# A change to a kernel

A Trainium2 kernel in Tile. Each change is traced through the code before it is run; then its result is given, and at the end why.

## The inputs

From the reference program:

~~~python
D_MODEL = 2048
BATCH = 1
SEQ = 128
DEPTH = 1
DEC_BATCH = 1
DEC_SEQ = 512
PAST_LEN = 256
GRID_W = 64
S5_WIDTH = D_MODEL // 2
S5_GROUP = 16
S5_GROUPS = S5_WIDTH // S5_GROUP
S5_STATE = 64
DT_MIN = 0.001
DT_MAX = 0.1
SC_WIDTH = D_MODEL // 4
SC_K = 3
CF_WIDTH = D_MODEL // 4
CF_K = 31
N_BRANCH = 3
SPLITS = (S5_WIDTH, S5_WIDTH + SC_WIDTH, S5_WIDTH + 2 * SC_WIDTH, S5_WIDTH + 3 * SC_WIDTH,
          S5_WIDTH + 3 * SC_WIDTH + 2 * CF_WIDTH)
IN_COLS = SPLITS[-1] + N_BRANCH * D_MODEL
N_KEYS = 128
N_EXPERTS = N_KEYS * N_KEYS
PEER_HEADS = 8
PEER_TOPK = 16
PEER_QDIM = 256
PEER_CHUNK = 128
ALPHA = (2 * DEPTH) ** 0.25
BETA = (8 * DEPTH) ** -0.25
LN_EPS = 1e-6
kernel_name = "hybrid_s5_conv_peer_diffusion_step"
_first_inputs = setup_inputs
_narrow_inputs = setup_inputs
~~~

The reference program's inputs, by name, type and shape:

~~~text
x_prompt: float32 [1, 128, 2048]
x_sample: float32 [1, 512, 2048]
state_ssm: float32 [1, 1, 2, 64, 64, 2]
c: float32 [1, 2048]
c_ctx: float32 [2048]
w_mod: float32 [1, 2048, 12288]
b_mod: float32 [1, 12288]
w_in: float32 [1, 2048, 9728]
s5_lam_re: float32 [1, 2, 64, 64]
s5_lam_im: float32 [1, 2, 64, 64]
s5_log_dt: float32 [1, 2, 64]
s5_b_re: float32 [1, 2, 64, 64, 16]
s5_b_im: float32 [1, 2, 64, 64, 16]
s5_c_re: float32 [1, 2, 64, 16, 64]
s5_c_im: float32 [1, 2, 64, 16, 64]
s5_d: float32 [1, 1024]
s5_w_glu: float32 [1, 1024, 1024]
sc_conv_w: float32 [1, 3, 512]
sc_conv_b: float32 [1, 512]
cf_conv_w: float32 [1, 31, 512]
cf_conv_b: float32 [1, 512]
cf_ln_g: float32 [1, 512]
cf_ln_b: float32 [1, 512]
w_pa: float32 [1, 1024, 2048]
w_pb: float32 [1, 512, 2048]
w_pc: float32 [1, 512, 2048]
w_o: float32 [1, 2048, 2048]
ln1_g: float32 [1, 2048]
ln1_b: float32 [1, 2048]
peer_w_q: float32 [1, 2048, 2048]
peer_k1: float32 [1, 128, 128]
peer_k2: float32 [1, 128, 128]
peer_u: float32 [1, 16384, 2048]
peer_v: float32 [1, 16384, 2048]
ln2_g: float32 [1, 2048]
ln2_b: float32 [1, 2048]
~~~

## The kernel

This version passes the check below. Parts that the changes do not touch are left out, as marked.

~~~python
import math
import numpy as np
import concourse.bass as bass
import concourse.tile as tile
from concourse import mybir
F32 = mybir.dt.float32
F32R = mybir.dt.float32r
I32 = mybir.dt.int32
U32 = mybir.dt.uint32
AF = mybir.ActivationFunctionType
ALU = mybir.AluOpType
AX = mybir.AxisListType
PSUM = bass.MemoryType.PSUM
DRAM = bass.MemoryType.DRAM
D = 2048
KT = 16
NT = 640
NP = 128
NL = 512
ALPHA = 2.0 ** 0.25
EPS = 1e-6
NSLOT = 80
C_ID, C_IOTA, C_LOW, C_UP, C_ONES = 0, 128, 256, 384, 512
C_N = 640
VERBOSE = False
def consts():
    c = np.zeros((128, C_N), np.float32)
    r = np.arange(128)
    c[:, C_ID:C_ID + 128] = np.eye(128)
    c[:, C_IOTA:C_IOTA + 128] = r[None]
    c[:, C_LOW:C_LOW + 128] = (r[:, None] // 16) < (r[None] // 16)
    c[:, C_UP:C_UP + 128] = (r[:, None] // 16) > (r[None] // 16)
    c[:, C_ONES:C_ONES + 128] = 1.0 / 512
    return c
def grid_pos():
    f = np.float32
    t = np.arange(NL)
    r = (t // 64).astype(f)
    col = (t % 64).astype(f)
    nf = D // 4
    freq = (f(1.0) / np.power(f(10000.0), np.arange(nf, dtype=f) / f(nf))).astype(f)
    ar = r[:, None] * freq
    ac = col[:, None] * freq
    return np.concatenate([np.sin(ar), np.cos(ar), np.sin(ac), np.cos(ac)], -1).astype(f)
def pos_parts(p):
    tab = np.zeros((128, 1024), np.float32)
    tab[:8] = p[::64, :1024]
    tab[64:] = p[:64, 1024:]
    t = np.arange(NL)
    oh = np.zeros((128, NL), np.float32)
    oh[t // 64, t] = 1.0
    oh[64 + t % 64, t] = 1.0
    return tab, oh
def layout(i):
    A = lambda x: np.ascontiguousarray(x)
# ... lines 56 to 66 left out
    def colmajor(w, kt):
        k, c = w.shape
        w = w.reshape(k // (128 * kt), kt, 128, c // 128, 128)
        return A(w.transpose(3, 0, 2, 1, 4))
# ... lines 71 to 74 left out
    o["wq"] = colmajor(n["peer_w_q"][0], 8)
    o["wo"] = A(n["w_o"][0].reshape(8, 2, 128, 4, 512).transpose(3, 0, 2, 1, 4))
    st = lambda x: x.transpose(0, 2, 1).reshape(128, 64)
    h0 = n["state_ssm"][0, 0]
    o["s5p"] = A(np.stack([
        st(n["s5_lam_re"][0]), st(n["s5_lam_im"][0]),
        st(np.broadcast_to(n["s5_log_dt"][0][:, :, None], (2, 64, 64))),
        st(h0[..., 0]), st(h0[..., 1])], 1))
    sb = lambda x: x.transpose(0, 2, 1, 3).reshape(128, 64, 16)
    o["s5b"] = A(np.stack([sb(n["s5_b_re"][0]), sb(n["s5_b_im"][0])], 1))
    sc = lambda x: x.transpose(0, 3, 1, 2).reshape(128, 64, 16)
    o["s5c"] = A(np.stack([sc(n["s5_c_re"][0]), sc(n["s5_c_im"][0])], 1))
    o["s5d"] = A(np.tile(n["s5_d"][0].reshape(64, 16).T, (8, 1)))
    o["scw"] = A(np.concatenate([n["sc_conv_w"][0], n["sc_conv_b"]], 0).reshape(4, 4, 128).transpose(2, 1, 0))
    cf = np.concatenate([n["cf_conv_w"][0], n["cf_conv_b"], n["cf_ln_g"], n["cf_ln_b"]], 0)
    o["cfw"] = A(cf.reshape(34, 4, 128).transpose(2, 1, 0))
    o["lnr"] = A(np.concatenate([n["ln1_g"], n["ln1_b"], n["ln2_g"], n["ln2_b"]], 0))
    o["k12"] = A(np.stack([n["peer_k1"][0].T, n["peer_k2"][0].T], 1))
    o["pu"] = A(n["peer_u"][0])
    o["pv"] = A(n["peer_v"][0])
    o["put"] = A(n["peer_u"][0].reshape(128, 128, 2, 8, 128).transpose(0, 2, 4, 3, 1))
    return o
UPS = (2, 2, 1, 0)
OHB, LAG, POOLS = (2, 3), 1, ()
STEPS = ((2, "b0"), (5, "b1"), (8, "t0"), (10, "b2"), (13, "t1"), (16, "b3"), (19, "t2"), (22, "b4"), (25, "t3"), (28, "t4"),
         (29, "p"), (31, "q0"), (39, "q1"), (57, "q2"))
def START(block, turn, params, part):
    f = dict(b=block, t=turn, p=params, q=part)
    return [(n, [(f[x[0]], [int(y) for y in x[1:]])]) for n, x in STEPS]
class Quarters(list):
    def __getitem__(self, i):
        p, kt, c = i
        return list.__getitem__(self, kt // 4)[p, kt % 4, c]
class Kern:
    def __init__(self, nc, tc, I, O):
        self.nc, self.tc, self.I, self.O = nc, tc, I, O
        self.raw_bufs, self.hl_bufs, self.fill = 2, 3, None
    def dump(self, name, ap):
        if name in self.O:
            self.nc.sync.dma_start(self.O[name], ap)
    def pool(self, name, side="left", space=None):
        kw = dict(space=space) if space is not None else dict(side=side, reuse_waits="tile")
        if space is PSUM:
            kw["reuse_waits"] = "tile"
        return self.tc.alloc_tile_pool(name=name, bufs=1, **kw)
    def close(self, *pools):
        for p in pools:
            p.release()
            if VERBOSE:
                p.print_usage()
    def setup(self):
        nc = self.nc
        self.dr = self.pool("dr", space=DRAM)
        self.cp = self.pool("const")
        self.wp = self.pool("stream")
        self.c = self.cp.tile([128, C_N], F32, name="cst")
        nc.sync.dma_start(self.c, self.I["cst"])
        self.ident = self.c[:, C_ID:C_ID + 128]
        self.iota = self.c[:, C_IOTA:C_IOTA + 128]
    def piece(self, src, shape, eng=None, rp=None, hl=None):
        nc = self.nc
        if not rp:
            raw = self.wp.tile([128] + shape, F32, name="wr", tag="wr", bufs=self.raw_bufs)
        else:
            raw = rp[0].tile([128] + shape, F32, name="wrx", tag="wrx", bufs=rp[1])
        nc.sync.dma_start(raw, src)
        h, l = hl or (self.wp.tile([128] + shape, F32R, name=n, tag=n, bufs=self.hl_bufs) for n in ("wh", "wl"))
        nc.scalar.copy(h, raw)
        (eng or nc.vector).tensor_sub(l, raw, h.bitcast(F32))
        return h, l
    def split(self, h, l, src):
        self.nc.scalar.copy(h, src)
        self.nc.vector.tensor_sub(l, src, h.bitcast(F32))
    def mod_init(self, lp, zp):
        nc = self.nc
        self.modc = self.cp.tile([128, 6, KT, 2], F32, name="modc")
        self.modr = self.dr.tile([2, 6, D], F32, name="modr")
        ct = lp.tile([128, KT, 2], F32, name="ct")
        nc.sync.dma_start(ct, self.I["cT"])
        sg = self.cs32 = self.mp.tile([128, KT, 2], F32, name="sg")
        nc.scalar.activation(sg, ct, AF.Sigmoid)
        nc.vector.tensor_mul(sg, sg, ct)
        self.cs = self.mp.tile([128, KT, 128], F32R, name="cs")
        z = zp.tile([128, KT, 128], F32, name="z", tag="xr", bufs=3)
# ... lines 159 to 162 left out
    def mod_chunk(self, n, ps, rp=None, tag="m", tb=4):
        nc = self.nc
        v, q = divmod(n, 4)
        acc = ps.tile([128, 512], F32, name="b", tag=tag, bufs=tb)
        for kp in range(8):
            if rp and kp in (1, 2, 4, 5, 6):
                raw = rp[0].tile([128, 2, 512], F32, name="wrx", tag="wrx", bufs=rp[1])
# ... lines 170 to 176 left out
            for k in range(2):
                for i, w in enumerate((h, l)):
                    nc.tensor.matmul(acc, self.cs[:, kp * 2 + k, :], w[:, k, :], start=kp + k + i == 0,
                                     stop=kp + k + i == 9)
            yield
        bm = self.mp.tile([2, 512], F32, name="bm", bufs=1)
        nc.sync.dma_start(bm, self.I["bmod"][:, n * 512:(n + 1) * 512])
        lo = self.mp.tile([2, 512], F32, name="ml", bufs=1)
        nc.scalar.copy(lo, acc[32:34])
        nc.vector.tensor_add(bm, bm, lo)
        m = self.mp.tile([2, 512], F32, name="m2", bufs=1)
        nc.vector.tensor_add(m, acc[:2], bm)
        yield
        pc = ps.tile([128, 4, 2], F32, name="b", tag=tag, bufs=tb)
        for j in range(4):
            nc.tensor.matmul(pc[:, j, :], m[:, j * 128:(j + 1) * 128], self.ident[:2, :2], start=True, stop=True)
        one = 1.0 if v in (1, 4) else 0.0
        nc.vector.tensor_scalar(self.modc[:, v, q * 4:(q + 1) * 4, :], pc, one, None, op0=ALU.add)
# ... lines 195 to 198 left out
    def late_mod(self, ps):
        for n in range(8, 24):
            yield from self.mod_chunk(n, ps)
    def rstd(self, pool, var, shape, name):
        nc = self.nc
        nb = 2 if shape[1] == 1 else 1
        v = pool.tile(shape, F32, name=name + "v", tag=name + "v", bufs=nb)
        y = pool.tile(shape, F32, name=name + "y", tag=name + "y", bufs=nb)
        t = pool.tile(shape, F32, name=name + "t", tag=name + "t", bufs=nb)
# ... lines 208 to 215 left out
    def ln_stats(self, pool, x):
        nc = self.nc
        st = pool.tile([128, 4, 6], F32, name="bst", tag="bst", bufs=2)
        for j in range(4):
            nc.vector.bn_stats(st[:, j, :], x[:, j * 512:(j + 1) * 512])
        mv = pool.tile([128, 2], F32, name="bmv", tag="bmv", bufs=2)
        nc.vector.bn_aggr(mv, st)
        return mv[:, 0:1], self.rstd(pool, mv[:, 1:2], [128, 1], "rs")
    def ln_rows(self, pool, x, out):
        m, r = self.ln_stats(pool, x)
        self.nc.vector.tensor_scalar(out, x, m, r, op0=ALU.subtract, op1=ALU.mult)
    def x_rows(self, pool, b, x):
        nc = self.nc
        nc.sync.dma_start(x, self.I["x"][b * 128:(b + 1) * 128])
        for j in range(4 if b else 0):
            s = slice(j * 512, j * 512 + 512)
            p = pool.tile([128, 512], F32, name="xp", tag="xp", bufs=1)
            nc.sync.dma_start(p, self.I["pos"][(b - 1) * 128:b * 128, s])
            nc.gpsimd.tensor_add(x[:, s], x[:, s], p)
    def modulate_T(self, pool, ps, xn, seq, v, h, l, t0, tag, tb):
        nc = self.nc
        for k4 in range(4):
            pt = ps.tile([128, 4, 128], F32, name="tp", tag=tag, bufs=tb)
# ... lines 239 to 241 left out
            m = pool.tile([128, 4, 128], F32, name="mm", tag="t4", bufs=2)
# ... lines 243 to 251 left out
    def start(self):
        nc = self.nc
        self.setup()
        self.mp = self.pool("mod")
        self.pp = self.pool("poles", side="right")
        self.xT = self.pool("xT")
        slot = lambda j, name, dt=F32R: self.xT.tile([128, 4, NT], dt, name=name, tag="x%d" % j, bufs=1)
        raw = [slot(q, "xn", F32) for q in range(4)]
        self.xh, self.xl = Quarters(), Quarters()
        self.g_d = self.dr.tile([48, 128, NT], F32, name="g_d")
# ... lines 262 to 265 left out
        ps = self.ps = self.pool("ps1", space=PSUM)
        tab = lp.tile([128, 1024], F32, name="ptab")
        oh = lp.tile([128, NL], F32, name="poh")
        def load(b):
            x = lp.tile([128, D], F32, name="xr", tag="xr", bufs=3)
            nc.gpsimd.dma_start(x, self.I["x"][b * 128:(b + 1) * 128])
            if b == 0:
                nc.gpsimd.dma_start(tab, self.I["ptab"])
                nc.gpsimd.dma_start(oh, self.I["poh"])
            return x
        def block(b):
            x, t = X[b], slice(b * 128 - 128, b * 128)
            for j in range(4 if b else 0):
                s = slice(j * 512, j * 512 + 512)
                k = slice(0, 8) if j < 2 else slice(64, 128)
                p = ps.tile([128, 512], F32, name="p", tag="m", bufs=4)
                nc.tensor.matmul(p, oh[k, t], tab[k, j % 2 * 512:j % 2 * 512 + 512], start=True, stop=True)
                nc.vector.tensor_add(x[:, s], x[:, s], p)
            self.ln_rows(lp, x, x)
        def turn(b):
            for k4 in range(4):
                p = ps.tile([128, 4, 128], F32, name="p", tag="m", bufs=4)
                for k in range(4):
                    kt = k4 * 4 + k
                    nc.tensor.transpose(p[:, k, :], X[b][:, kt * 128:(kt + 1) * 128], self.ident)
                nc.scalar.copy(raw[k4][:, :, b * 128:b * 128 + 128], p)
            if b < 2:
                X.append(load(b + 3))
        def quarter(q):
            T = []
            for k in range(4):
                kt = q * 4 + k
                if k % 2 == 0:
                    T.append(lp.tile([128, D], F32, name="mm", tag="xr", bufs=3)[:, :2 * NT]
# ... lines 300 to 311 left out
        X = [load(b) for b in range(3)]
        def params():
            self.s5_params(tp)
            self.close(tp)
            self.gtp = self.pool("gates")
            self.early = Early(self, ps)
        def part(q):
            quarter(q)
            self.early.products(q)
# ... lines 321 to 337 left out
    def exp_acc(self, P, out, x, n, tag):
        nc = self.nc
        v = nc.vector
        t = lambda nm, dt=F32: P.tile([128, n], dt, name=tag + nm)
        k, r, q = t("k"), t("r"), t("q")
        ki = t("i", I32)
        M = 12582912.0
# ... lines 345 to 357 left out
    def cmul(self, P, out, a, b, shape, tag, eng=None):
        e = eng or self.nc.vector
        t1 = P.tile(shape, F32, name=tag + "1", tag=tag + "1", bufs=1)
        t2 = P.tile(shape, F32, name=tag + "2", tag=tag + "2", bufs=1)
        e.tensor_mul(t1, a[0], b[0])
        e.tensor_mul(t2, a[1], b[1])
        e.tensor_sub(out[0], t1, t2)
        t1 = P.tile(shape, F32, name=tag + "1", tag=tag + "1", bufs=1)
        t2 = P.tile(shape, F32, name=tag + "2", tag=tag + "2", bufs=1)
        e.tensor_mul(t1, a[0], b[1])
        e.tensor_mul(t2, a[1], b[0])
        e.tensor_add(out[1], t1, t2)
    def s5_params(self, P):
        nc = self.nc
        v = nc.vector
        prm = P.tile([128, 5, 64], F32, name="prm")
        nc.sync.dma_start(prm, self.I["s5p"])
        self.dcol = self.pp.tile([128, 64], F32, name="dcol")
        nc.sync.dma_start(self.dcol, self.I["s5d"])
        lr, li = prm[:, 0], prm[:, 1]
        dt = P.tile([128, 64], F32, name="dt")
        self.exp_acc(P, dt, prm[:, 2], 64, "ea")
        x2 = P.tile([128, 2, 64], F32, name="x2")
        ang = P.tile([128, 64], F32, name="ang")
# ... lines 382 to 385 left out
        mag = P.tile([128, 2, 64], F32, name="mag")
        f = lambda t: t.rearrange("p a b -> p (a b)")
        self.exp_acc(P, f(mag), f(x2), 128, "eb")
        M = 12582912.0
        sc = P.tile([128, 2, 64], F32, name="sc")
        k = P.tile([128, 2, 64], F32, name="sk")
# ... lines 392 to 405 left out
        PW = P.tile([128, 16, 2, 64], F32, name="PW")
# ... lines 407 to 418 left out
        for lo, n in ((1, 4), (5, 3)):
            self.cmul(P, [PW[:, lo + 8:lo + 8 + n, r] for r in range(2)], [PW[:, lo + 4:lo + 4 + n, r] for r in range(2)],
                      [bc(4, n, r) for r in range(2)], [128, n, 64], "cq")
        den = P.tile([128, 64], F32, name="den")
        t = P.tile([128, 64], F32, name="zt")
        am = P.tile([128, 64], F32, name="am")
        Z = self.pp.tile([128, 2, 64], F32, name="Z")
# ... lines 426 to 431 left out
        u = P.tile([128, 64], F32, name="zu")
# ... lines 433 to 441 left out
        self.A8 = self.mp.tile([128, 2, 2, 64], F32, name="A8")
# ... lines 443 to 445 left out
        self.A3 = self.mp.tile([128, 2, 64], F32, name="A3")
        v.tensor_copy(self.A3, PW[:, 7])
        self.TI = self.mp.tile([128, 2, 64], F32, name="TI")
        self.cmul(P, (self.TI[:, 0], self.TI[:, 1]), e(5), (prm[:, 3], prm[:, 4]), [128, 64], "cp")
        self.PB = self.pp.tile([128, 2, 64, 8], F32, name="PB")
        self.PC = self.pp.tile([128, 2, 64, 8], F32, name="PC")
        for s in range(8):
            for lo, ex in ((0, (4 - s, s - 4)), (64, (s - 3, 3 - s))):
                for T, x in zip((self.PB, self.PC), ex):
                    nc.gpsimd.tensor_copy(T[lo:lo + 64, :, :, s], PW[lo:lo + 64, x + 4])
        self.BxT_d = self.dr.tile([16, 128, 4, 2, 128], F32, name="BxT_d")
        self.Cx_d = self.dr.tile([16, 128, 2, 4, 128], F32, name="Cx_d")
        self.K_d = self.dr.tile([16, 128, 4, 128], F32, name="K_d")
    def s5_tables(self, P, ps, j):
        nc = self.nc
        e = nc.vector
        g0 = j * 4
        B = P.tile([128, 2, 4, 16], F32, name="tB", bufs=2)
        nc.sync.dma_start(B, self.I["s5b"][:, :, g0:g0 + 4, :])
        C = P.tile([128, 2, 4, 16], F32, name="tC", bufs=2)
        nc.sync.dma_start(C, self.I["s5c"][:, :, g0:g0 + 4, :])
        Cn = P.tile([128, 2, 4, 16], F32, name="tCn", bufs=1)
        e.tensor_scalar(Cn, C, -1.0, None, op0=ALU.mult)
        zb = [self.Z[:, r, g0:g0 + 4][:, :, None].to_broadcast([128, 4, 16]) for r in range(2)]
        Bb = P.tile([128, 2, 4, 16], F32, name="tBb", bufs=2)
        self.cmul(P, (Bb[:, 0], Bb[:, 1]), zb, (B[:, 0], B[:, 1]), [128, 4, 16], "cb", e)
        sh = [128, 4, 8, 16]
        pw = lambda T: [T[:, r, g0:g0 + 4, :][:, :, :, None].to_broadcast(sh) for r in range(2)]
        ch = lambda T: [T[:, r][:, :, None, :].to_broadcast(sh) for r in range(2)]
        def build(T, W, N, name):
            o = P.tile([128, 2] + sh[1:], F32, name=name, tag=name, bufs=1)
            p, w, wi = pw(T), ch(W), ch(N)
            t1 = P.tile(sh, F32, name="tt1", tag="tt1", bufs=1)
            t2 = P.tile(sh, F32, name="tt2", tag="tt2", bufs=1)
            e.tensor_mul(t1, p[0], w[0])
            e.tensor_mul(t2, p[1], w[1])
            e.tensor_sub(o[:, 0], t1, t2)
            t1 = P.tile(sh, F32, name="tt1", tag="tt1", bufs=1)
            t2 = P.tile(sh, F32, name="tt2", tag="tt2", bufs=1)
            e.tensor_mul(t1, p[0], wi[1])
            e.tensor_mul(t2, p[1], wi[0])
            e.tensor_add(o[:, 1], t1, t2)
            return o.rearrange("p r g s c -> p r g (s c)")
        Bx = build(self.PB, Bb, Bb, "tBx")
        Cx = build(self.PC, C, Cn, "tCx")
        kf = ps.tile([128, 4, 128], F32, name="m", tag="m", bufs=4)
        kb = ps.tile([128, 4, 128], F32, name="m", tag="m", bufs=4)
        for g in range(4):
            for k, lo in ((kf, 0), (kb, 64)):
                for r in range(2):
                    nc.tensor.matmul(k[:, g, :], Bx[lo:lo + 64, r, g, :], Cx[lo:lo + 64, r, g, :],
                                     start=r == 0, stop=r == 1)
        ks = P.tile([128, 4, 128], F32, name="tks", tag="tt2", bufs=1)
        nc.scalar.copy(ks, kf)
        K = P.tile([128, 4, 128], F32, name="tK", bufs=2)
        nc.vector.tensor_add(K, kb, ks)
        mk = lambda c: self.c[:, c:c + 128].bitcast(U32)[:, None, :].to_broadcast([128, 4, 128])
        nc.vector.copy_predicated(K, mk(C_LOW), ks)
        nc.vector.copy_predicated(K, mk(C_UP), kb)
        for g in range(4):
            nc.vector.scalar_tensor_tensor(K[:, g, :], self.ident, self.dcol[:, g0 + g:g0 + g + 1], K[:, g, :],
                                           op0=ALU.mult, op1=ALU.add)
        nc.scalar.dma_start(self.K_d[j], K)
        bt = P.tile([128, 4, 2, 128], F32, name="tbt", bufs=1)
        for r in range(2):
            p = ps.tile([128, 4, 128], F32, name="m", tag="m", bufs=4)
            for g in range(4):
                nc.tensor.transpose(p[:, g, :], Bx[:, r, g, :], self.ident)
            nc.scalar.copy(bt[:, :, r, :], p)
        nc.scalar.dma_start(self.BxT_d[j], bt)
        nc.scalar.dma_start(self.Cx_d[j], Cx)
    def proj_cols(self, ct, ps):
        acc = [ps.tile([128, 320], F32, name="a", tag="a", bufs=4) for _ in range(2)]
        hl = [self.piece(self.I["win"][ct, kh], [8, 128], None, kh and self.more) for kh in range(2)]
        self.mm_T(acc, hl, self.xh, self.xl, [(0, 320), (320, 320)], 8, self.fill)
        return acc
    def mm_T(self, acc, hl, xh, xl, cols, kpp, fill=None):
        nc = self.nc
        nk = len(hl) * kpp
        for kt in range(nk):
            h, l = hl[kt // kpp]
            h, l = h[:, kt % kpp, :], l[:, kt % kpp, :]
            for w, x, i in ((h, xh, 0), (h, xl, 1), (l, xh, 2)):
                for a, (c0, n) in zip(acc, cols):
                    nc.tensor.matmul(a, w, x[:, kt, c0:c0 + n], start=kt == 0 and i == 0, stop=kt == nk - 1 and i == 2)
            if fill and kt % 4 == 3:
                next(fill, None)
    def evac(self, out, acc, fn=AF.Copy):
        for j, a in enumerate(acc):
            self.nc.scalar.activation(out[:, j * 320:(j + 1) * 320], a, fn)
    def padded(self, P, pad, name, bufs=1):
        t = P.tile([128, NT + 45], F32, name=name, tag=name, bufs=bufs)[:, :NT + 3 * pad]
        for o in (0, pad + NP, 2 * pad + NT):
            self.nc.gpsimd.memset(t[:, o:o + pad], 0.0)
        return t, (t[:, pad:pad + NP], t[:, 2 * pad + NP:2 * pad + NT])
    def conv(self, P, t, pad, taps, w, bias, name, eng):
        n = NT + pad
        o = P.tile([128, NT + 15], F32, name=name, tag=name, bufs=1)[:, :n]
        eng.tensor_scalar(o, t[:, 0:n], w[:, 0:1], bias, op0=ALU.mult, op1=ALU.add)
        for k in range(1, taps):
            eng.scalar_tensor_tensor(o, t[:, k:k + n], w[:, k:k + 1], o, op0=ALU.mult, op1=ALU.add)
        return o[:, :NP], o[:, NP + pad:]
    def times(self, out, acc, g):
        a, b = out
        self.nc.vector.tensor_mul(a, acc[0][:, :NP], g[:, :NP])
        self.nc.vector.tensor_mul(b[:, :192], acc[0][:, NP:], g[:, NP:320])
        self.nc.vector.tensor_mul(b[:, 192:], acc[1], g[:, 320:])
    def conv_branches(self, P, ps):
        nc = self.nc
        self.z_d = self.dr.tile([128, 4, NT], F32, name="z_d")
        self.ys_d = self.dr.tile([128, 4, NT], F32, name="ys_d")
        cw = P.tile([128, 4, 34], F32, name="cfw")
        nc.sync.dma_start(cw, self.I["cfw"])
        w = P.tile([128, 4, 4], F32, name="scw")
        nc.sync.dma_start(w, self.I["scw"])
        zt = P.tile([128, 4, NT], F32, name="zt")
        for j in range(4):
            gb = P.tile([128, NT], F32, name="gb", tag="gb", bufs=2)
# ... lines 564 to 566 left out
            c = P.tile([128, NT], F32, name="scc", tag="gb", bufs=2)
# ... lines 568 to 572 left out
            y = P.tile([128, NT], F32, name="scy", tag="scy", bufs=1)
# ... lines 574 to 583 left out
        for half in range(2):
            cs = slice(half * 320, half * 320 + 320)
            mu = ps.tile([128, 320], F32, name="m", tag="m", bufs=4)
# ... lines 587 to 590 left out
            var = ps.tile([128, 320], F32, name="m", tag="m", bufs=4)
            for j in range(4):
                sq = P.tile([128, 320], F32, name="zsq", tag="zsq", bufs=1)
# ... lines 594 to 596 left out
            for j in range(4):
# ... lines 598 to 600 left out
                sq = P.tile([128, 320], F32, name="zsq", tag="zsq", bufs=1)
# ... lines 602 to 604 left out
    def s5_in(self, P, ps, j):
        nc = self.nc
        u = P.tile([128, NT], F32, name="u", tag="u", bufs=2)
        self.evac(u, self.proj_cols(j, ps))
        uc = u.rearrange("p (c s) -> p s c", s=8)
        ut = P.tile([NSLOT, 8, 8, 16], F32, name="ut", tag="ut", bufs=1)
        for s4 in range(2):
            p = ps.tile([NSLOT, 4, 128], F32, name="m", tag="m", bufs=4)
            for s in range(4):
                nc.tensor.transpose(p[:, s, :], uc[:, s4 * 4 + s, :], self.ident)
            nc.scalar.copy(ut[:, :, s4 * 4:s4 * 4 + 4, :].rearrange("c g s h -> c s g h"),
                           p.rearrange("c s (g h) -> c s g h", h=16))
        U = P.tile([128, 8, NSLOT], F32, name="U", tag="U", bufs=1)
        for h in range(2):
            p = ps.tile([128, 4, NSLOT], F32, name="m", tag="m", bufs=4)
            for g in range(4):
                nc.tensor.transpose(p[:, g, :], ut[:, h * 4 + g].rearrange("c s h -> c (s h)"),
                                    self.ident[:NSLOT, :NSLOT])
            nc.scalar.copy(U[:, h * 4:h * 4 + 4, :], p)
        nc.scalar.dma_start(self.U_d[j], U)
        for h in range(2):
            bt = P.tile([128, 4, 2, 128], F32, name="bt", tag="bt", bufs=2)
            nc.sync.dma_start(bt, self.BxT_d[2 * j + h])
            g0 = j * 8 + h * 4
            for r in range(2):
                p = ps.tile([128, 4, NSLOT], F32, name="m", tag="m", bufs=4)
# ... lines 631 to 637 left out
    def s5_scan(self, P):
        nc = self.nc
        T, F = self.T, self.FIN
# ... lines 641 to 643 left out
        def step(e, q, src, dst, n, nm):
            A = self.A8[q]
            sh = [128, 2, 2, 64]
            m1 = P.tile(sh, F32, name=nm + "1", tag=nm + "1", bufs=1)[q, :n]
            m2 = P.tile(sh, F32, name=nm + "2", tag=nm + "2", bufs=1)[q, :n]
            bc = lambda r: A[:, r][:, None].to_broadcast([64, n, 2, 64])
            e.tensor_add(m1, dst, src)
            e.tensor_mul(m2, m1, bc(1))
            e.tensor_mul(dst, m1, bc(0))
            e.tensor_sub(dst[:, :, 0], dst[:, :, 0], m2[:, :, 1])
            e.tensor_add(dst[:, :, 1], dst[:, :, 1], m2[:, :, 0])
# ... lines 655 to 667 left out
        st = P.tile([128, 2, 64], F32, name="st")
        self.cmul(P, (st[:, 0], st[:, 1]), (self.A3[:, 0], self.A3[:, 1]), (F[:, 0], F[:, 1]), [128, 64], "cf", nc.gpsimd)
        nc.gpsimd.dma_start(self.O["state"], st)
    def s5_out(self, P, ps, j):
        nc = self.nc
        K = P.tile([128, 2, 4, 128], F32, name="K", tag="K", bufs=1)
        nc.sync.dma_start(K, self.K_d[2 * j:2 * j + 2].rearrange("h p g n -> p h g n"))
        U = P.tile([128, 8, NSLOT], F32, name="U2", tag="U", bufs=1)
        nc.sync.dma_start(U, self.U_d[j])
        ys = P.tile([NSLOT, 8, 8, 16], F32, name="ys", tag="ut", bufs=1)
        for h in range(2):
            C = P.tile([128, 2, 4, 128], F32, name="C", tag="bt", bufs=2)
            nc.sync.dma_start(C, self.Cx_d[2 * j + h])
            p = ps.tile([NSLOT, 4, 128], F32, name="m", tag="m", bufs=4)
            for g in range(4):
                G = j * 8 + h * 4 + g
                nc.tensor.matmul(p[:, g, :], U[:, h * 4 + g, :], K[:, h, g, :], start=True, stop=False)
                for r in range(2):
                    nc.tensor.matmul(p[:, g, :], self.T[:, :, r, G], C[:, r, g, :], start=False, stop=r == 1)
            nc.scalar.copy(ys[:, :, h * 4:h * 4 + 4, :].rearrange("c s g h -> c g s h"),
                           p.rearrange("c g (s h) -> c g s h", h=16))
        y = P.tile([128, NT], F32, name="yo", tag="u", bufs=2)
        yc = y.rearrange("p (c s) -> p s c", s=8)
        for s4 in range(2):
            p = ps.tile([128, 4, NSLOT], F32, name="m", tag="m", bufs=4)
            for s in range(4):
                nc.tensor.transpose(p[:, s, :], ys[:, s4 * 4 + s].rearrange("c g h -> c (g h)"),
                                    self.ident[:NSLOT, :NSLOT])
            nc.scalar.activation(yc[:, s4 * 4:s4 * 4 + 4, :], p, AF.Gelu_apprx_tanh)
        nc.scalar.dma_start(self.ya_d[j], y)
    def gates(self, ps, n):
        for ct in range(self.ngates, self.ngates + n):
            self.gate(ct, self.proj_cols(28 + ct, ps))
            self.ngates += 1
    def gate(self, ct, acc):
        g = self.gtp.tile([128, NT], F32, name="g", tag="g", bufs=2)
        self.evac(g, acc, AF.Sigmoid)
        self.nc.scalar.dma_start(self.g_d[ct], g)
    def project(self):
        nc = self.nc
        ps = self.ps
        self.U_d = self.dr.tile([8, 128, 8, NSLOT], F32, name="U_d")
        self.ya_d = self.dr.tile([8, 128, NT], F32, name="ya_d")
        P = self.pool("prep", side="right")
        self.more = (P, 2)
        for j in range(16):
            self.gates(ps, self.GATES[0] * (j + 1) // 16 - self.ngates)
            self.s5_tables(P, ps, j)
        self.close(P, self.pp)
        P = self.pool("s5", side="right")
        self.more = None
        self.T = P.tile([128, NSLOT, 2, 64], F32, name="T")
        self.FIN = P.tile([128, 2, 64], F32, name="FIN")
# ... lines 721 to 723 left out
        self.fill = self.late_mod(ps)
        self.gates(ps, self.GATES[1])
        for j in range(8):
            self.s5_out(P, ps, j)
# ... lines 728 to 731 left out
        self.more = (cv, 2)
        self.conv_branches(cv, ps)
        self.more = None
        self.close(cv)
        self.glp = self.pool("glu", side="right")
        G = self.glp
        self.ah = G.tile([128, 8, NT], F32R, name="ah")
        self.al = G.tile([128, 8, NT], F32R, name="al")
# ... lines 740 to 742 left out
        for _ in self.fill:
            pass
        self.close(ps, self.gtp, self.xT, self.mp)
    GATES = (14, 12)
    def load_b(self, src):
        t = self.glp.tile([128, NT], F32, name="yr", tag="yr", bufs=2)
        self.nc.sync.dma_start(t, src)
        return t
    def merge(self):
        nc = self.nc
        ps = self.pool("ps2", space=PSUM)
        P = self.pool("branch")
        yh = P.tile([128, 16, NT], F32R, name="yh")
        yl = P.tile([128, 16, NT], F32R, name="yl")
        cols = [(0, 320), (320, 320)]
        for k in range(8):
            acc = [ps.tile([128, 320], F32, name="a", tag="a", bufs=8) for _ in range(2)]
            self.mm_T(acc, [self.piece(self.I["wglu"][k, 0], [8, 128])], self.ah, self.al, cols, 8)
            y = self.load_b(self.ya_d[k])
            s = self.glp.tile([128, NT], F32, name="sg", tag="sg", bufs=1)
# ... lines 763 to 770 left out
        self.hh = self.hp.tile([128, KT, NT], F32R, name="hh")
        self.hl = self.hp.tile([128, KT, NT], F32R, name="hl")
        G = self.pool("gated", side="right")
        for dt in range(KT):
            pa = self.piece(self.I["wpa"][dt, 0], [8, 128])
            pb = self.piece(self.I["wpbc"][dt, 0], [8, 128])
            m = G.tile([128, NT], F32, name="mg", tag="mg", bufs=2)
            for i, (p, s, k0) in enumerate(((pa, slice(0, 8), 0), (pb, slice(0, 4), 8), (pb, slice(4, 8), 12))):
                acc = [ps.tile([128, 320], F32, name="a", tag="a", bufs=8) for _ in range(2)]
                n = s.stop - s.start
                self.mm_T(acc, [(p[0][:, s], p[1][:, s])], yh[:, k0:k0 + n], yl[:, k0:k0 + n], cols, n)
                for a, (c0, w) in zip(acc, cols):
                    c = slice(c0, c0 + w)
                    g = G.tile([128, w], F32, name="gt", tag="gt", bufs=5)
# ... lines 785 to 792 left out
    XB = 5
    rb = 2
    def rows(self, P, src, tag):
        t = P.tile([128, 512], F32, name=tag, tag=tag, bufs=self.rb)
        self.nc.sync.dma_start(t, src.to_broadcast([128, 512]))
        return t
    def wo(self, blocks, X, M, ps, eng=None):
        nc = self.nc
        for b in blocks:
            X[b] = self.xp.tile([128, D], F32, name="x", tag="x8", bufs=self.XB)
        for n2 in range(2):
            acc = {(n, b): ps.tile([128, 512], F32, name="a", tag="a", bufs=6) for n in range(2) for b in blocks}
# ... lines 805 to 817 left out
            for n in range(2):
                s = slice((n2 * 2 + n) * 512, (n2 * 2 + n) * 512 + 512)
                for b in blocks:
                    g = self.rows(M, self.modr[min(b, 1), 2:3, s], "r1")
                    t = M.tile([128, 512], F32, name="gy", tag="gy", bufs=1)
# ... lines 823 to 840 left out
    def queries(self, blocks, ps):
        nc = self.nc
        S = {b: self.xp.tile([128, 16, 128], F32, name="S", tag="x8", bufs=self.XB) for b in blocks}
# ... lines 844 to 846 left out
        def scores(ct, q):
            sp = ps.tile([128, 4, 128], F32, name="sp", tag="a", bufs=6)
            for b in blocks:
                nc.tensor.matmul(sp[:, off[b] // 128, :], q[:, off[b]:off[b] + 128], self.k12[:, ct % 2, :],
                                 start=True, stop=True)
            for b in blocks:
                nc.scalar.copy(S[b][:, ct, :], sp[:, off[b] // 128, :])
        last = None
        for ct in range(16):
            acc = ps.tile([128, 512], F32, name="a", tag="a", bufs=6)
# ... lines 857 to 859 left out
            q = self.xp.tile([128, 384], F32, name="q", tag="q", bufs=2)
# ... lines 861 to 866 left out
    def affine_ln(self, T, x, r, tag="r1", rows=None):
        m, q = self.ln_stats(T, x)
        for n in range(4):
            s = slice(n * 512, n * 512 + 512)
            for j, (a, o0, o1) in enumerate(((m, ALU.subtract, ALU.mult), (q, ALU.mult, ALU.add))):
                g = rows[j][:, s] if rows else self.rows(T, self.I["lnr"][r + j:r + j + 1, s], tag)
                self.nc.vector.scalar_tensor_tensor(x[:, s], x[:, s], a, g, op0=o0, op1=o1)
    def top16(self, vals, idx, src):
        v = self.nc.vector
        v.max(vals[:, 0:8], src)
        v.max_index(idx[:, 0:8], vals[:, 0:8], src)
        v.match_replace(src, vals[:, 0:8], src, -3.0e38)
        v.max(vals[:, 8:16], src)
        v.max_index(idx[:, 8:16], vals[:, 8:16], src)
    def choose(self, T, ps, b, S):
        nc = self.nc
        v = nc.vector
        V = T.tile([128, 16, 16], F32, name="V", tag="V", bufs=1)
        IX = T.tile([128, 16, 16], U32, name="IX", tag="IX", bufs=1)
        for c in range(16):
            self.top16(V[:, c], IX[:, c], S[:, c])
        IF = T.tile([128, 16, 16], F32, name="IF", tag="IF", bufs=1)
# ... lines 889 to 892 left out
        cand = T.tile(sh, F32, name="cand", tag="Gs", bufs=1)
        v.tensor_add(cand, v2[:, :, 0][:, :, :, None].to_broadcast(sh), v2[:, :, 1][:, :, None, :].to_broadcast(sh))
        TV = T.tile([128, 8, 16], F32, name="TV", tag="TV", bufs=1)
        SE = T.tile([128, 8, 16], U32, name="SE", tag="SE", bufs=1)
        for h in range(8):
            self.top16(TV[:, h], SE[:, h], cand[:, h].rearrange("p a b -> p (a b)"))
        I12 = T.tile([128, 3, 128], F32, name="I12", tag="I12", bufs=1)
        ab = T.tile([128, 2, 8, 16], F32, name="ab", tag="ab", bufs=1)
        au = T.tile([128, 2, 8, 16], U32, name="au", tag="au", bufs=1)
# ... lines 902 to 904 left out
        for j in range(2):
            oh = T.tile(sh, F32, name="oh", tag="Gs", bufs=1)
# ... lines 907 to 913 left out
        sm = T.tile([128, 8], F32, name="sm", tag="sm", bufs=1)
# ... lines 915 to 918 left out
        if b == 0:
            idx = self.ip.tile([128, 128], I32, name="idx")
            t = T.tile([128, 128], F32, name="it", tag="ab", bufs=1)
            v.scalar_tensor_tensor(t, I12[:, 0], 128.0, I12[:, 1], op0=ALU.mult, op1=ALU.add)
            v.tensor_copy(idx, t)
            gg = self.ip.tile([128, 128], F32, name="gg")
# ... lines 925 to 927 left out
        it = T.tile([128, 3, 128], F32, name="itT", tag="itT", bufs=1)
        p = ps.tile([128, 3, 128], F32, name="g", tag="m", bufs=2)
# ... lines 930 to 932 left out
        gr = T.tile([128, 128, 2], F32R, name="gr", tag="IF", bufs=1)
# ... lines 934 to 937 left out
        def products(n, oh, dd, st, pace):
            p = ps.tile([128, 2, 2, 128], F32, name="g", tag="m", bufs=2)
            for j in range(2):
                i = nc.tensor.matmul(p[:, j], oh[:, 1, j], dd[:, j], start=True, stop=True)
                if pace is not None:
                    self.tc.add_manual_dep(i.ins, pace.name, mybir.DependencyInfo(
# ... lines 944 to 950 left out
        for n in range(64):
            if n % 16 == 0:
                st = T.tile([128, 128, 32], F32, name="Gs", tag="Gs", bufs=1)
            t = slice(2 * n, 2 * n + 2)
            sh = [128, 2, 2, 128]
            oh = T.tile(sh, F32R, name="oh", tag="oa", bufs=OHB[0])
# ... lines 957 to 960 left out
            dd = T.tile(sh, F32R, name="dd", tag="od", bufs=OHB[1])
# ... lines 962 to 967 left out
    def gather_row(self, table, s):
        r = self.gp.tile([128, D], F32, name="gr", tag="gr", bufs=2)
        self.nc.gpsimd.indirect_dma_start(out=r, out_offset=None, in_=self.I[table],
                                          in_offset=bass.IndirectOffsetOnAxis(ap=self.idx[:, s:s + 1], axis=0))
        return r
    def gathers(self):
        nc = self.nc
        x = self.gp.tile([128, D], F32, name="gx", tag="gx", bufs=1)
        nc.sync.dma_start(x, self.h2_d)
        ga = self.gp.tile([128, 128], F32, name="ga")
        y = None
        R = {}
        for s in range(256 + 2):
            if s >= 2:
# ... lines 982 to 984 left out
                elif s - 2 == 128:
                    nc.scalar.activation(ga, ga, AF.Gelu_apprx_tanh)
                    nc.vector.tensor_mul(ga, ga, self.gg)
                    y = self.gy = self.gp.tile([128, D], F32, name="gy", tag="gx", bufs=1)
# ... lines 989 to 991 left out
                self.tc.add_manual_dep(i.ins, self.pace.name, mybir.DependencyInfo(
# ... lines 993 to 996 left out
    def advance(self, n):
        for _ in range(n):
            if self.done < 258:
                next(self.steps)
                self.done += 1
                if self.done == 258:
                    self.finish_context(self.gp, self.gy)
    AHEAD = sorted([4 * n + 3 for n in range(32)] + [4 * n + 1 for n in range(2, 31, 2)] + [124, 125, 126])
    def up(self, e, P, bufs, ps, tag, tb, eng=None, rp=None):
        a = ps.tile([128, 512], F32, name="u", tag=tag, bufs=tb)
        hl = [self.piece(self.I["put"][e, kh], [8, 128], eng, rp if kh else None) for kh in range(2)]
        self.mm_T([a], hl, self.hh, self.hl, [(NP, NL)], 8)
        t = P.tile([128, 512], F32, name="wt", tag="wt", bufs=bufs)
        self.nc.scalar.activation(t, a, AF.Gelu_apprx_tanh)
        return t
    def weigh(self, e, t, P):
        nc = self.nc
        if e % 4 == 0:
            self.Gt = self.Gp.tile([128, 16, 4, 32], F32, name="G", tag="G", bufs=2)
# ... lines 1016 to 1021 left out
        else:
            h, l = (P.tile([128, 4, 128], F32R, name=n, tag=n, bufs=2) for n in ("Wh", "Wl"))
# ... lines 1024 to 1027 left out
    def rows_of_v(self, n, d):
        return [self.piece(self.I["pv"][(4 * n + 2 * p) * 128:(4 * n + 2 * p + 2) * 128, d * 512:d * 512 + 512]
                           .rearrange("(e p) d -> p e d", p=128), [2, 512]) for p in range(2)]
    def last_rows_of_v(self, d):
        nc = self.nc
        raw = self.gp.tile([128, 4, 512], F32, name="lv", tag="gr", bufs=2)
# ... lines 1034 to 1043 left out
    def down(self, n, W, ps, V=None):
        nc = self.nc
        def part(tb, d, hl):
            a = ps.tile([128, 512], F32, name="v", tag="v", bufs=6)
# ... lines 1048 to 1082 left out
    def residual_row(self):
        self.g2 = self.gp.tile([128, D], F32, name="g2", tag="gx", bufs=1)
        self.nc.sync.dma_start(self.g2, self.modr[1, 5:6, :].to_broadcast([128, D]))
    def residual(self, d):
        nc = self.nc
        c = slice(d * 512, d * 512 + 512)
        for tb in range(4):
            x = self.gp.tile([128, 512], F32, name="fx", tag="r1", bufs=2)
            nc.sync.dma_start(x, self.x1_d[tb + 1, :, c])
            y = self.acc[:, tb, c]
            nc.gpsimd.tensor_mul(y, y, self.g2[:, c])
            nc.vector.scalar_tensor_tensor(y, x, ALPHA, y, op0=ALU.mult, op1=ALU.add)
    def last_rows(self, t):
        self.fr = [t.tile([128, D], F32, name="G", tag="G", bufs=2) for _ in range(2)]
        for j, t in enumerate(self.fr):
            self.nc.sync.dma_start(t, self.I["lnr"][2 + j:3 + j].to_broadcast([128, D]))
    def finish_context(self, F, y):
        nc = self.nc
        x = F.tile([128, D], F32, name="fx", tag="gr", bufs=2)
        nc.sync.dma_start(x, self.x1_d[0])
        for n in range(4):
            s = slice(n * 512, n * 512 + 512)
            nc.gpsimd.tensor_mul(y[:, s], y[:, s], self.rows(F, self.modr[0, 5:6, s], "r1"))
            nc.vector.scalar_tensor_tensor(x[:, s], x[:, s], ALPHA, y[:, s], op0=ALU.mult, op1=ALU.add)
        self.affine_ln(F, x, 2)
        nc.scalar.dma_start(self.O["y"][:NP], x)
    def finish_latents(self, tb):
# ... lines 1110 to 1112 left out
        mq = self.gp.tile([128, 1], F32, name="mq", tag="mq", bufs=2)
# ... lines 1114 to 1125 left out
    def peer(self):
        nc = self.nc
        self.x1_d = self.dr.tile([5, 128, D], F32, name="x1_d")
        self.h2_d = self.dr.tile([128, D], F32, name="h2_d")
        self.G_d = self.dr.tile([32, 16, 128, 128], F32, name="G_d")
        self.ip = self.pool("ids")
        self.k12 = self.ip.tile([128, 2, 128], F32, name="k12")
        nc.sync.dma_start(self.k12, self.I["k12"])
        self.xp = self.pool("rows", side="right")
        M = self.pool("wo", side="right")
        ps = self.pool("ps3", space=PSUM)
        X = {}
        A, B = [2, 3, 4], [1, 0]
        self.l1 = [M.tile([128, D], F32, name="l1%d" % j) for j in range(2)]
# ... lines 1140 to 1146 left out
        C = self.pool("choose", side="right")
        for blocks in (A, B):
            S = self.queries(blocks, ps)
            for b in blocks:
                self.choose(C, ps, b, S[b])
        H = self.pool("ahead")
        self.t_d = self.dr.tile([len(self.AHEAD), 128, 512], F32, name="t_d")
# ... lines 1154 to 1157 left out
        self.acc = ap.tile([128, 4, D], F32, name="acc")
        P = self.pool("W", side="right")
        self.Gp = P
        ps = self.pool("ps5", space=PSUM)
        W = {}
        self.gp = self.pool("gather")
        self.steps, self.done = self.gathers(), 0
        for e in range(128):
            if e in self.AHEAD:
                t = self.gp.tile([128, 512], F32, name="wt", tag="wt", bufs=2)
# ... lines 1168 to 1180 left out
class Early:
    def __init__(self, kern, ps):
        self.k, self.ps = kern, ps
        self.P = kern.pool("early")
        self.acc = [[ps.tile([128, 320], F32, name="a", tag="a", bufs=4) for _ in range(2)] for _ in range(2)]
    def products(self, q):
        k, nc = self.k, self.k.nc
        if q % 2 == 0:
            self.w = [k.piece(k.I["win"][28 + ct, q // 2], [8, 128],
                              hl=[self.P.tile([128, 8, 128], F32R, name=n, tag=n, bufs=2) for n in ("eh", "el")])
# ... lines 1191 to 1202 left out
def build(nc, tc, I, O):
    k = Kern(nc, tc, I, O)
    k.start()
    k.project()
    k.merge()
    k.peer()
    k.close(k.wp, k.cp, k.dr)
def kernel(**inputs):
# ... lines 1211 to 1214 left out
    I = {k[3:]: nc.dram_tensor(k, a.shape, mybir.dt.from_np(a.dtype), kind="ExternalInput").ap()
         for k, a in arrays.items()}
    O = {k: nc.dram_tensor("out_" + k, s, F32, kind="ExternalOutput").ap()
# ... lines 1218 to 1225 left out
~~~

## The check

Each version is built for the chip and then run in the instruction-level simulator with its race detector on. The run must end, and the outputs must be finite and agree with the reference within bounds. A version can fail by a data race, a semaphore race, a deadlock, NaN or inf, wrong values, a read of memory that it has not written, or a refusal by the build. The simulator fills memory that was never written with NaN and refuses most reads of bytes that still belong to an earlier tile. Tile gives a tile its slot at its first write; tiles of one tag take their slots in the order in which the code first writes them, while other ready work may be reordered; a deadlock over slots is found when the kernel is built.

## Change 1, to the kernel above

~~~diff
--- before.py
+++ after.py
@@ -20,16 +20,15 @@
 ALPHA = 2.0 ** 0.25
 EPS = 1e-6
 NSLOT = 80
-C_ID, C_IOTA, C_LOW, C_UP, C_ONES = 0, 128, 256, 384, 512
-C_N = 640
+C_ID, C_IOTA, C_ONES, C_DIAG = 0, 128, 256, 384
+C_N = 400
 VERBOSE = False
 def consts():
     c = np.zeros((128, C_N), np.float32)
     r = np.arange(128)
     c[:, C_ID:C_ID + 128] = np.eye(128)
     c[:, C_IOTA:C_IOTA + 128] = r[None]
-    c[:, C_LOW:C_LOW + 128] = (r[:, None] // 16) < (r[None] // 16)
-    c[:, C_UP:C_UP + 128] = (r[:, None] // 16) > (r[None] // 16)
+    c[:, C_DIAG:C_DIAG + 16] = r[:, None] % 16 == r[None, :16]
     c[:, C_ONES:C_ONES + 128] = 1.0 / 512
     return c
 def grid_pos():
@@ -84,7 +83,7 @@
     o["s5b"] = A(np.stack([sb(n["s5_b_re"][0]), sb(n["s5_b_im"][0])], 1))
     sc = lambda x: x.transpose(0, 3, 1, 2).reshape(128, 64, 16)
     o["s5c"] = A(np.stack([sc(n["s5_c_re"][0]), sc(n["s5_c_im"][0])], 1))
-    o["s5d"] = A(np.tile(n["s5_d"][0].reshape(64, 16).T, (8, 1)))
+    o["s5d"] = A(n["s5_d"][0].reshape(8, 128).T)
     o["scw"] = A(np.concatenate([n["sc_conv_w"][0], n["sc_conv_b"]], 0).reshape(4, 4, 128).transpose(2, 1, 0))
     cf = np.concatenate([n["cf_conv_w"][0], n["cf_conv_b"], n["cf_ln_g"], n["cf_ln_b"]], 0)
     o["cfw"] = A(cf.reshape(34, 4, 128).transpose(2, 1, 0))
@@ -372,7 +371,7 @@
         v = nc.vector
         prm = P.tile([128, 5, 64], F32, name="prm")
         nc.sync.dma_start(prm, self.I["s5p"])
-        self.dcol = self.pp.tile([128, 64], F32, name="dcol")
+        self.dcol = self.pp.tile([128, 8], F32, name="dcol")
         nc.sync.dma_start(self.dcol, self.I["s5d"])
         lr, li = prm[:, 0], prm[:, 1]
         dt = P.tile([128, 64], F32, name="dt")
@@ -450,12 +449,12 @@
         self.PB = self.pp.tile([128, 2, 64, 8], F32, name="PB")
         self.PC = self.pp.tile([128, 2, 64, 8], F32, name="PC")
         for s in range(8):
-            for lo, ex in ((0, (4 - s, s - 4)), (64, (s - 3, 3 - s))):
+            for lo, ex in ((0, (s - 3, s - 4)), (64, (4 - s, 3 - s))):
                 for T, x in zip((self.PB, self.PC), ex):
                     nc.gpsimd.tensor_copy(T[lo:lo + 64, :, :, s], PW[lo:lo + 64, x + 4])
         self.BxT_d = self.dr.tile([16, 128, 4, 2, 128], F32, name="BxT_d")
         self.Cx_d = self.dr.tile([16, 128, 2, 4, 128], F32, name="Cx_d")
-        self.K_d = self.dr.tile([16, 128, 4, 128], F32, name="K_d")
+        self.K_d = self.dr.tile([8, 128, 240], F32, name="K_d")
     def s5_tables(self, P, ps, j):
         nc = self.nc
         e = nc.vector
@@ -488,24 +487,27 @@
             return o.rearrange("p r g s c -> p r g (s c)")
         Bx = build(self.PB, Bb, Bb, "tBx")
         Cx = build(self.PC, C, Cn, "tCx")
-        kf = ps.tile([128, 4, 128], F32, name="m", tag="m", bufs=4)
-        kb = ps.tile([128, 4, 128], F32, name="m", tag="m", bufs=4)
+        kd = ps.tile([128, 2, 4, 16], F32, name="m", tag="m", bufs=4)
         for g in range(4):
-            for k, lo in ((kf, 0), (kb, 64)):
+            for d, lo, c in ((0, 0, slice(112, 128)), (1, 64, slice(0, 16))):
                 for r in range(2):
-                    nc.tensor.matmul(k[:, g, :], Bx[lo:lo + 64, r, g, :], Cx[lo:lo + 64, r, g, :],
+                    nc.tensor.matmul(kd[:, d, g, :], Cx[lo:lo + 64, r, g, :], Bx[lo:lo + 64, r, g, c],
                                      start=r == 0, stop=r == 1)
-        ks = P.tile([128, 4, 128], F32, name="tks", tag="tt2", bufs=1)
-        nc.scalar.copy(ks, kf)
-        K = P.tile([128, 4, 128], F32, name="tK", bufs=2)
-        nc.vector.tensor_add(K, kb, ks)
-        mk = lambda c: self.c[:, c:c + 128].bitcast(U32)[:, None, :].to_broadcast([128, 4, 128])
-        nc.vector.copy_predicated(K, mk(C_LOW), ks)
-        nc.vector.copy_predicated(K, mk(C_UP), kb)
-        for g in range(4):
-            nc.vector.scalar_tensor_tensor(K[:, g, :], self.ident, self.dcol[:, g0 + g:g0 + g + 1], K[:, g, :],
+        if j % 2 == 0:
+            self.ks = P.tile([128, 2, 8, 16], F32, name="tks", bufs=2)
+        nc.scalar.copy(self.ks[:, :, j % 2 * 4:j % 2 * 4 + 4, :], kd)
+        if j % 2:
+            p = ps.tile([128, 2, 128], F32, name="m", tag="m", bufs=4)
+            for d in range(2):
+                nc.tensor.transpose(p[:, d, :], self.ks[:, d].rearrange("p g c -> p (g c)"), self.ident)
+            K = P.tile([128, 240], F32, name="tK", bufs=2)
+            nc.scalar.copy(K[:, 128:], p[:, 0, 16:])
+            nc.scalar.copy(K[:, :128], p[:, 1])
+            k0 = K[:, 112:128]
+            nc.vector.tensor_add(k0, k0, p[:, 0, :16])
+            nc.vector.scalar_tensor_tensor(k0, self.c[:, C_DIAG:C_DIAG + 16], self.dcol[:, j // 2:j // 2 + 1], k0,
                                            op0=ALU.mult, op1=ALU.add)
-        nc.scalar.dma_start(self.K_d[j], K)
+            nc.scalar.dma_start(self.K_d[j // 2], K)
         bt = P.tile([128, 4, 2, 128], F32, name="tbt", bufs=1)
         for r in range(2):
             p = ps.tile([128, 4, 128], F32, name="m", tag="m", bufs=4)
@@ -611,7 +613,7 @@
         for s4 in range(2):
             p = ps.tile([NSLOT, 4, 128], F32, name="m", tag="m", bufs=4)
             for s in range(4):
-                nc.tensor.transpose(p[:, s, :], uc[:, s4 * 4 + s, :], self.ident)
+                nc.tensor.transpose(p[:, s, :], uc[:, 7 - s4 * 4 - s, :], self.ident)
             nc.scalar.copy(ut[:, :, s4 * 4:s4 * 4 + 4, :].rearrange("c g s h -> c s g h"),
                            p.rearrange("c s (g h) -> c s g h", h=16))
         U = P.tile([128, 8, NSLOT], F32, name="U", tag="U", bufs=1)
@@ -670,8 +672,10 @@
         nc.gpsimd.dma_start(self.O["state"], st)
     def s5_out(self, P, ps, j):
         nc = self.nc
-        K = P.tile([128, 2, 4, 128], F32, name="K", tag="K", bufs=1)
-        nc.sync.dma_start(K, self.K_d[2 * j:2 * j + 2].rearrange("h p g n -> p h g n"))
+        K = P.tile([128, 8, 128], F32, name="K", tag="K", bufs=1)
+        for s in range(8):
+            nc.sync.dma_start(K[s * 16:s * 16 + 16], self.K_d[j].rearrange("(g c) x -> c g x", c=16)
+                              [:, :, s * 16:s * 16 + 128])
         U = P.tile([128, 8, NSLOT], F32, name="U2", tag="U", bufs=1)
         nc.sync.dma_start(U, self.U_d[j])
         ys = P.tile([NSLOT, 8, 8, 16], F32, name="ys", tag="ut", bufs=1)
@@ -681,7 +685,7 @@
             p = ps.tile([NSLOT, 4, 128], F32, name="m", tag="m", bufs=4)
             for g in range(4):
                 G = j * 8 + h * 4 + g
-                nc.tensor.matmul(p[:, g, :], U[:, h * 4 + g, :], K[:, h, g, :], start=True, stop=False)
+                nc.tensor.matmul(p[:, g, :], U[:, h * 4 + g, :], K[:, h * 4 + g, :], start=True, stop=False)
                 for r in range(2):
                     nc.tensor.matmul(p[:, g, :], self.T[:, :, r, G], C[:, r, g, :], start=False, stop=r == 1)
             nc.scalar.copy(ys[:, :, h * 4:h * 4 + 4, :].rearrange("c s g h -> c g s h"),
~~~

### Trace

1. The hunks, in order.
- Constants: `C_LOW` and `C_UP` go, `C_ONES` moves to 256, `C_DIAG` takes 384:400, `C_N` = 400.
- `consts`: writes the `r % 16` diagonal, [128,16].
- `layout`: `s5d` becomes [128,8].
- `s5_params`: `dcol` becomes [128,8].
- `PB` exponents are mirrored in s; `PC` is unchanged; `K_d` becomes [8,128,240].
- `s5_tables`: `kf` and `kb` (two PSUM tiles, tag "m") become one tile `kd` [128,2,4,16]. The matmul operands swap. New are `self.ks` (tag "tks", bufs 2), PSUM `p` [128,2,128] and `K` [128,240].
- `s5_in`: the transposes read `uc[:, 7 - s4*4 - s]`.
- `s5_out`: `K` [128,8,128] is filled by 8 DMAs from `K_d[j]`.
- `s5_out` matmul: the index becomes `K[:, h*4+g, :]`.

2. Constants. The ranges 0:128, 128:256, 256:384 and 384:400 are disjoint and end at `C_N`. Both printed uses of `C_LOW` and `C_UP` are removed. The readers of `C_ONES` are left out (conv_branches).

3. `dcol`. `reshape(8,128).T` gives `dcol[p,J] = d[J*128+p]`, with p = g*16+c for group 8J+g. It is read at `j // 2` for j = 1, 3, …, 15, so columns 0 to 7, all inside the tile.

4. Exponents. Do the indices stay within the range of `PW` used before?
- Forward `PB`: s-3 runs -3..4, index 1..8, the same set as old 4-s.
- Backward `PB`: 4-s runs 4..-3, index 8..1, the same set as old s-3.
- New slot s equals old slot 7-s: 4-(7-s) = s-3 and (7-s)-3 = 4-s.
- `s5_in` reverses likewise: s4=0 reads times 7,6,5,4 and s4=1 reads 3,2,1,0. U row (s,c) holds time 7-s, matching `BxT` row (s,c). The product of `bt` and `U` is left out (lines 631 to 637).

5. Values of K.
- d=0 takes columns 112:128, s=7, exponent 4. With `PC` exponent t-4 the total is t, so `kd[(t,co),0,g,ci]` is the forward kernel at lag t.
- d=1 takes columns 0:16, s=0, exponent 4. With 3-t the total is 7-t, the backward kernel at lag 7-t.
- After the transposes, `p[(g,ci),d,(t,co)]`. Block m of `K` (15 blocks of 16): m=0..7 is backward lag 7-m from `K[:, :128]`, and m=8..14 is forward lag 1..7 from `p[:, 0, 16:]`, 112 columns on both sides.
- Block 7 (`k0`) gains forward lag 0 and `C_DIAG * dcol`.
- `s5_out` row block s reads columns s*16 to s*16+128, so output t sees m = s+t. Input time is 7-s, so the lag is t-(7-s) = m-7.
- s=0,t=0: m=0, backward lag 7. s=3,t=4: m=7, the diagonal. s=7,t=7: m=14, ending at column 240, the tile's width.
The arithmetic reproduces the old masked K.

6. Lifetime of `self.ks`. Allocated at even j, with groups 0:4 written at even j and 4:8 at odd j before the transposes read it. Group order is 8J+0..3, then 8J+4..7, matching `K_d[j // 2]`. Eight tiles rotate over 2 slots, and each is released by its own transposes. It costs 1024 B × 2 per partition while `tK` drops from 2048 × 2 to 960 × 2, so the pool does not grow. Leaving tag "tt2" removes a slot wait, which only loosens the order.

7. Tag "m" slots. Even j takes `kd` and two `p`; odd j takes four tiles. Each is released by readers that need no later "m" tile: `kd` by the ScalarE copy, the new `p` by two copies and one add. No cycle forms over the 4 slots. `kd` is 512 B and `p` 1024 B, each within one 2 KiB bank.

8. Operands. The transposes read SBUF fp32 [128,128] and write PSUM fp32. `tensor_add(k0, k0, p[:, 0, :16])` has one PSUM input. The `scalar_tensor_tensor` inputs all start at partition 0. ScalarE and VectorE both read `p`. The add reads `k0`, written by the second copy, and Tile serialises two engines on one bank of a tensor, which also covers the first copy. The `s5_out` DMAs write SBUF partitions s*16.. through dim 0 and do the regrouping on the DRAM side. Tile's dependency on `K_d[j]` orders them after the store.

9. Accumulation groups in `kd`. The order is (g,d,r): each pair runs `start=True` then `stop=True` before the next opens. The Trainium skill, "PSUM — Partial Sum Buffer", states that a first matmul clears bits and not data over the bank, and that matmuls complete in program order. No group is open when another starts, so finished sums survive.

10. Row tiles. Which part of the array does each matmul into `kd` use?
- d=0: `Cx[0:64, …]`, `Bx[0:64, …]`, K=64 at partition 0.
- d=1: `Cx[64:128, …]`, `Bx[64:128, …]`, K=64 at partition 64.
The Trainium skill, "TensorE: Matmul & The Clock Gate", states that the row tile follows the operands' start partition and that matmuls on distinct row groups run concurrently, a few ns apart. So d=0 and d=1 are different row tiles.

11. Banks for those writes. Before, `kf` took rows 0:64 and `kb` rows 64:128, and two live tiles never share a bank. Now `kd[:, 0, g]` sits at bytes g*64 and `kd[:, 1, g]` at 256+g*64 of one bank, both on all 128 partitions, so all four quadrants.
- j=0, g=0: (d0,r0), (d0,r1), then (d1,r0) directly behind, from the other row tile.
- Then (d1,r1) is followed by g=1 (d0,r0), switching back. There are 7 switches per j, over 16 values of j.
Is there a wait between (d0,r1) and (d1,r0)? Both read only `Bx` and `Cx`, complete before either starts, and they write disjoint columns. Tile gives two TensorE instructions queue order only, which is not enough across row tiles. The Trainium skill, "PSUM — Partial Sum Buffer", states that different row tiles may not access one bank at the same time, that software must synchronise them, and that such writes raised the collision error from 4 fp32 columns up. Here N is 16. In-order completion does not prevent overlap, and no printed line puts a semaphore between them. This is a PSUM bank conflict.

12. Weighing. Steps 2 to 9 close: indices, values, slots and first writes hold. Step 11 stands, in the very first `s5_tables` call, and on any schedule that leaves the two row tiles adjacent without a wait. It is met before any changed `s5_in` or `s5_out` line runs. The forecast is a data race: TensorE writes from row tiles 0 and 64 into the single bank of `kd`.

Verdict before the run: it fails with a data race (chance of passing: 10 in 100).

### Result

The version failed with a data race.

~~~text
PsumBankConflict: PSUM bank conflict (core 0): PE WRITE(m_1458) and the earlier PE WRITE(m_1458) both use PSUM bank 1, partitions 0-31, and nothing orders them: the earlier instruction is PE instruction #539 and engine PE is only synchronized with PE instructions through #474. PSUM collision: two Tensor Engine matmuls from different row tiles (stationary operands at SBUF partitions 0 and 64, tiling mode 64x128) write the same PSUM bank quadrant (partitions 0-127 and 0-127) without ordering. The PE array runs different row tiles of one tiling mode concurrently; on trn2 this is NRT error 1004 (PSUM_COLLISION) at 4 or more fp32 columns per matmul and silently wrong sums at 1-2 columns.
Prior Instruction I-1460 :  PE Matmult wait:S[DVE_49]>=301 out=[dt.float32@m_1458_set:[[128, 128], [1, 16]]] in=[dt.float32@tBx_1436_set+624:[[1024, 64], [1, 16]], dt.float32@tCx_1447_set+512:[[1024, 64], [1, 128]]] start_tensor_calc=False stop_tensor_calc=True tile_size=(64, 128) tile_position=(0, 0) 
Current Instruction I-1461 :  PE Matmult out=[dt.float32@m_1458_set+64:[[128, 128], [1, 16]]] in=[dt.float32@tBx_1436_set+65536:[[1024, 64], [1, 16]], dt.float32@tCx_1447_set+65536:[[1024, 64], [1, 128]]] start_tensor_calc=True stop_tensor_calc=False tile_size=(64, 128) tile_position=(64, 0) 
~~~

## Trying a fix

Steps 10 and 11 found this fault. Instructions I-1460 at `tile_position=(0, 0)` and I-1461 at `(64, 0)` write `m_1458`, the first `kd`, in bank 1 without a wait. Each value of `d` needs its own PSUM tile.

~~~diff
--- before.py
+++ after.py
@@ -488,13 +488,14 @@
         Bx = build(self.PB, Bb, Bb, "tBx")
         Cx = build(self.PC, C, Cn, "tCx")
-        kd = ps.tile([128, 2, 4, 16], F32, name="m", tag="m", bufs=4)
+        kd = [ps.tile([128, 4, 16], F32, name="m", tag="m", bufs=4) for _ in range(2)]
         for g in range(4):
             for d, lo, c in ((0, 0, slice(112, 128)), (1, 64, slice(0, 16))):
                 for r in range(2):
-                    nc.tensor.matmul(kd[:, d, g, :], Cx[lo:lo + 64, r, g, :], Bx[lo:lo + 64, r, g, c],
+                    nc.tensor.matmul(kd[d][:, g, :], Cx[lo:lo + 64, r, g, :], Bx[lo:lo + 64, r, g, c],
                                      start=r == 0, stop=r == 1)
         if j % 2 == 0:
             self.ks = P.tile([128, 2, 8, 16], F32, name="tks", bufs=2)
-        nc.scalar.copy(self.ks[:, :, j % 2 * 4:j % 2 * 4 + 4, :], kd)
+        for d in range(2):
+            nc.scalar.copy(self.ks[:, d, j % 2 * 4:j % 2 * 4 + 4, :], kd[d])
         if j % 2:
             p = ps.tile([128, 2, 128], F32, name="m", tag="m", bufs=4)
~~~

Two live tiles never share a bank, so rows 0:64 and rows 64:128 write apart, as `kf` and `kb` did. Even `j` now takes four "m" tiles and odd `j` five, over 4 slots; each is freed by readers that need no later "m" tile, so no cycle forms. The two copies fill both halves of `self.ks`. A wrong value in a left-out `bt` product, hidden by the early stop, is the main remaining risk. Chance of passing: 88 in 100.

The patched version passed the check.

The run confirms the split: with one PSUM tile for each value of `d`, the check passes, and its value comparison covers the compact `K` and the new DMAs. The patch cures the fault and keeps the compact layout. It gives up the shared bank: one more "m" tile and one more ScalarE copy for each `j`. The patched version was not run on a chip.

## Why change 1 failed

The deciding rule is the one that step 11 takes from the page "PSUM — Partial Sum Buffer": different row tiles may not access one bank at the same time, software must synchronise them, and disjoint columns do not help. Before the change, `kf` and `kb` kept the alternating row tiles in two live tiles, which never share a bank.

A chip would be harmed: that page reports error 1004 from 4 fp32 columns per matmul, and these write 16 (not run on a chip).

The trace in hindsight. The forecast was right. Step 11 decided it, on the row tiles established in step 10, and it named the reported pair, (d0,r1) then (d1,r0) at g=0.

The failing version was built, which settles its space in step 6 and its slot cycle in step 7. The message does not print j, so step 12's "very first `s5_tables` call" is likely, not shown.

Steps 2, 4 and 5 rested on left-out lines: the readers of `C_ONES`, the product of `bt` and `U`, and the filling of `PW`. The patched version leaves these parts of the change as they were, and its outputs agree with the reference within bounds, which bears the three steps out. It needs five "m" tiles at odd `j`, and its build shows no deadlock over the 4 slots.

To carry over. When a change merges PSUM output tiles, check the start partition of the operands of every matmul that now writes the shared bank. Matmuls from different row tiles of one tiling mode must not write the same PSUM bank quadrant without a wait or an explicit drain between them, even at disjoint columns; separate live PSUM tiles avoid it.
